# A change to a kernel

A Trainium2 kernel in Tile for eight cores. Each change is traced through the code before it is run; then its result is given, and at the end why.

## The inputs

From the reference program:

~~~python
D_MODEL = 1024
BATCH = 1
SEQ = 1024
DEPTH = 2
DEC_BATCH = 1
DEC_SEQ = 256
PAST_LEN = 128
N_MIXERS = 2
N_ATTN_LAYERS = (DEPTH + 1) // 2
N_SSM_LAYERS = DEPTH // 2
GROUP_PATTERNS = ((128, 1), (512, 4), (2048, 16))
N_ATT_GROUPS = len(GROUP_PATTERNS)
HEADS_PER_GROUP = 16
HEAD_DIM = 64
ATT_WIDTH = HEADS_PER_GROUP * HEAD_DIM
ATT_IN_COLS = N_ATT_GROUPS * 3 * ATT_WIDTH + ATT_WIDTH
ROPE_THETA = 10000.0
SSM_WIDTH = D_MODEL
SSM_GROUP = 16
SSM_GROUPS = SSM_WIDTH // SSM_GROUP
SSM_STATE = 64
SSM_CHUNK = 128
DT_MIN = 0.001
DT_MAX = 0.1
NORM_EPS = 1e-6
kernel_name = "hybrid_dilated_attn_s5_encoder"
~~~

The reference program's inputs, by name, type and shape, before any split over the cores:

~~~text
x_prompt: bfloat16 [1, 1024, 1024]
x_sample: bfloat16 [1, 256, 1024]
attn_norm: bfloat16 [1, 1024]
attn_w_in: bfloat16 [1, 1024, 10240]
attn_w_out: bfloat16 [1, 1024, 1024]
ssm_norm: bfloat16 [1, 1024]
ssm_w_in: bfloat16 [1, 1024, 2048]
ssm_a_re: bfloat16 [1, 2, 64, 64]
ssm_a_im: bfloat16 [1, 2, 64, 64]
ssm_log_step: bfloat16 [1, 2, 64]
ssm_b_re: bfloat16 [1, 2, 64, 64, 16]
ssm_b_im: bfloat16 [1, 2, 64, 64, 16]
ssm_c_re: bfloat16 [1, 2, 64, 16, 64]
ssm_c_im: bfloat16 [1, 2, 64, 16, 64]
ssm_d: bfloat16 [1, 1024]
ssm_w_glu: bfloat16 [1, 1024, 1024]
ssm_b_glu: bfloat16 [1, 1024]
ssm_w_out: bfloat16 [1, 1024, 1024]
final_norm: bfloat16 [1024]
~~~

## The kernel

This version passes the check below. Parts that the changes do not touch are left out, as marked.

~~~python
import math
import numpy as np
import concourse.bass as bass
import concourse.tile as tile
from concourse import mybir
F32 = mybir.dt.float32
BF = mybir.dt.bfloat16
H = mybir.dt.float16
AF = mybir.ActivationFunctionType
ALU = mybir.AluOpType
X = mybir.AxisListType.X
D = 1024
KC = 8
TP, TS = 1024, 256
T = TP + TS
NEG = -1.0e30
ALL8 = ("core_a", "core_b", "hbm")
GROUPS = [list(range(8))]
ET = mybir.EngineType
EPS = 1e-6
def input_shard_spec():
    g = (None, None, ALL8)
    return {
        "x_prompt": (None, ALL8, None),
        "x_sample": (None, ALL8, None),
        "ssm_a_re": g + (None,),
        "ssm_a_im": g + (None,),
        "ssm_log_step": g,
        "ssm_b_re": g + (None, None),
        "ssm_b_im": g + (None, None),
        "ssm_c_re": g + (None, None),
        "ssm_c_im": g + (None, None),
        "ssm_d": (None, ALL8),
    }
class Seg:
    def __init__(self, seq, g):
        self.seq, self.g = seq, g
        self.off = 0 if seq == 0 else TP
        self.S = TP if seq == 0 else TS
        self.dil = (1, 4, 16)[g]
        self.L = self.S // self.dil
        self.banded = self.L >= 128
        if self.banded:
            self.nt = self.L // 128
            self.cols = [(c, t) for c in range(self.dil) for t in range(self.nt)]
            self.vt = []
            for c in range(self.dil):
                b = [0] + list(range(64, self.L, 128)) + [self.L]
                self.vt += [(c, b[i], b[i + 1]) for i in range(len(b) - 1)]
            self.w = min(256, self.L)
            if self.nt == 2:
                self.w = 192
        else:
            self.cols = list(range(self.S // 128))
            self.vt = [(j, 0, 128) for j in self.cols]
            self.w = 128
        self.ncol = len(self.cols)
    def toks(self, ap, c, lo, hi):
        if self.banded:
            return ap[:, self.dil * lo + c:self.dil * (hi - 1) + c + 1:self.dil]
        st = self.ncol
        return ap[:, st * lo + c:st * (hi - 1) + c + 1:st]
    def q(self, ap, col):
        if self.banded:
            c, t = self.cols[col]
            return self.toks(ap, c, 128 * t, 128 * t + 128)
        return self.toks(ap, col, 0, 128)
    def win(self, col):
        if self.banded:
            c, t = self.cols[col]
            lo, hi = max(0, 128 * t - 64), min(self.L, 128 * t + 192)
            return lo, hi, lo - (128 * t - 64)
        return 0, 128, 256 if self.L == 64 else 384
    def k(self, ap, col):
        lo, hi, _ = self.win(col)
        return self.toks(ap, self.cols[col][0] if self.banded else col, lo, hi)
    def blocks(self, col):
        if not self.banded:
            return [(0, 128, col)]
        c, t = self.cols[col]
        lo, hi, _ = self.win(col)
        mid = 128 * t + 64
        base = c * (self.nt + 1)
        return [(0, mid - lo, base + t), (mid - lo, hi - mid, base + t + 1)]
SEGS = {(s, g): Seg(s, g) for s in range(2) for g in range(3)}
def consts():
    c = {}
    inv = 10000.0 ** (-np.arange(0, 64, 2, dtype=np.float64) / 64)
    inv = inv.astype(np.float32)
    ang = np.arange(TP, dtype=np.float32)[:, None] * inv[None, :]
    cs = np.tile(np.concatenate([np.cos(ang).T[:, :512], np.sin(ang).T[:, :512], np.cos(ang).T[:, 512:], np.sin(ang).T[:, 512:]], 1), (4, 1))
    c["cs"] = cs
    p = np.arange(128)[:, None]
    k = np.arange(256)[None, :] - p
    band = np.where((k >= 0) & (k <= 128), 0.0, NEG)
    q = np.arange(128)
    b64 = np.where(q[:, None] % 2 == q[None] % 2, 0.0, NEG)
    b16 = np.where(q[:, None] % 8 == q[None] % 8, 0.0, NEG)
    c["mask"] = np.concatenate([band, b64, b16], 1)
    gf = [np.arange(n)[None, :] // d == p for n, d in ((512, 4), (1024, 8), (256, 2))]
    c["gf"] = np.concatenate(gf, 1)
    ms = [p % d == np.arange(d)[None] for d in (4, 8, 2)]
    c["ms"] = np.concatenate(ms, 1)
    E = np.zeros((128, 8, 240))
    for g in range(8):
        for cc in range(16):
            E[16 * g + cc, g, 112 + cc] = 1
    c["E"] = E.reshape(128, -1)
    nv = np.zeros((2, 17))
    nv[0, :8] = np.arange(7, -1, -1)
    nv[1, :8] = np.arange(8)
    nv[0, 8:] = np.arange(9)
    nv[1, 8:] = np.arange(8, -1, -1)
    kv = np.concatenate([np.arange(128), np.arange(32)])
    sg = np.ones((128, 1))
    sg[:64, 0] = -1
    c["f32s"] = np.concatenate([np.tile(nv.reshape(1, -1), (128, 1)), np.tile(kv[None], (128, 1)), sg,
                                np.full((128, 1), np.pi / 2), np.full((128, 1), EPS)], 1)
    c["bo"] = p % 32 == q[None] % 32
    c["id"] = np.eye(128)
    c["d16"] = np.arange(16)[:, None] == np.arange(128)[None] % 16
    return c
DBG = None
def kernel(tc, ins, outs):
    import ml_dtypes
    nc = tc.nc
    V, A, G, PE, SP = nc.vector, nc.scalar, nc.gpsimd, nc.tensor, nc.sync
    C = consts()
    I32 = mybir.dt.int32
    def dbg(name, t, shape, dt):
        if DBG is not None:
            d = nc.dram_tensor("dbg_" + name, list(shape), dt)
            SP.dma_start(out=d[:], in_=t)
    def load_const(pool, name, dt, q=SP):
        a = C[name].astype({BF: ml_dtypes.bfloat16, H: np.float16, F32: np.float32}[dt])
        t = pool.tile(list(a.shape), dt, name="k_" + name)
        q.dma_start(out=t[:], in_=nc.inline_tensor(a, name="c_" + name)[:, :])
        return t
    def rsqrt(pool, y, x, shape, nm):
        t = pool.tile(shape, F32, name="rt" + nm)[:]
        A.activation(out=y, in_=x, func=AF.Abs_reciprocal_sqrt, scale=1.0 / D, bias=epst)
        V.tensor_scalar(out=x, in0=x, scalar1=1.0 / D, scalar2=EPS, op0=ALU.mult, op1=ALU.add)
        V.tensor_tensor(out=t, in0=y, in1=y, op=ALU.mult)
        V.scalar_tensor_tensor(out=t, in0=t, scalar=-0.5, in1=x, op0=ALU.mult, op1=ALU.mult)
        V.scalar_tensor_tensor(out=y, in0=t, scalar=1.5, in1=y, op0=ALU.add, op1=ALU.mult)
    def tt(e, out, in0, in1, op=ALU.mult):
        e.tensor_tensor(out=out, in0=in0, in1=in1, op=op)
    MAGIC = 12582912.0
    DG = 16
    pid = SP.partition_id()
    from contextlib import ExitStack
    with ExitStack() as es:
        K = es.enter_context(tc.sbuf_pool(name="keep", bufs=1))
        B = es.enter_context(tc.sbuf_pool(name="big", bufs=1))
        xo = K.tile([128, D], BF, name="xo")
        xos = K.tile([32, D], BF, name="xos")
        idb = K.tile([128, 128], BF, name="idb")
        idh = K.tile([128, 128], H, name="idh")
        gTb = K.tile([128, 3, KC], BF, name="gTb")
        gT = K.tile([128, 3, KC], F32, name="gT")
        g1, g2 = gT[:, 0], gT[:, 1]
        fs = K.tile([128, 197], F32, name="fs")
        nvv = fs[:, 0:34].rearrange("p (d n) -> p d n", d=2)
        kv, sgn, hpi, epst = fs[:, 34:194], fs[:, 194:195], fs[:, 195:196], fs[:, 196:197]
        yT = K.tile([128, 8, 160], BF, name="yT")
        yAll = K.tile([128, 8, 160], BF, name="yAll")
        bg = K.tile([128, KC], F32, name="bg")
        zer = K.tile([128, 512], H, name="zer")
        ones = K.tile([128, 128], BF, name="ones")
        def load_vec(i, nm):
            with nc.allow_non_contiguous_dma(reason="small"):
                SP.dma_start(out=gTb[:, i], in_=ins[nm][0, :].rearrange("(k p) -> p k", p=128))
        def cdram(name, dt):
            a = C[name].astype({BF: ml_dtypes.bfloat16, H: np.float16, F32: np.float32}[dt])
            return nc.inline_tensor(a, name="c_" + name)[:, :]
        Wb = K.tile([128, DG, 128], BF, name="Wb")
        Wb2 = K.tile([128, DG, 128], BF, name="Wb2")
        Wc = K.tile([128, DG, 9, 16], BF, name="Wc")
        Wc2 = K.tile([128, DG, 9, 16], BF, name="Wc2")
        M0 = K.tile([128, 8, 128], BF, name="M0")
        ck = K.tile([128, DG, 160], BF, name="ck")
        sk = K.tile([128, DG, 160], BF, name="sk")
        rho = K.tile([128, DG], F32, name="rho")
        xTp = B.tile([128, KC, TP], H, name="xTp", tag="a")
        xTs = B.tile([128, KC, TS], H, name="xTs", tag="a2")
        QK = B.tile([128, 8, T], H, name="QK", tag="b")
        Wall = B.tile([128, KC, 10, 128], BF, name="Wall", tag="c")
        PO = {}
        off = 0
        for key, S_ in SEGS.items():
            PO[key] = (off, S_.ncol, S_.w)
            off += 2 * S_.ncol * S_.w
        Pall = B.tile([128, off], H, name="Pall", tag="p")
        R = B.tile([128, 8192], H, name="R", tag="r")
        def P(s, g):
            o, n, w = PO[s, g]
            return Pall[:, o:o + 2 * n * w].rearrange("p (h n w) -> p h n w", h=2, n=n)
        wsrc = ins["attn_w_in"][0].rearrange("(k p) n -> p k n", p=128)
        QG = {("q", 0): 0, ("q", 1): 1, ("k", 0): 2, ("k", 1): 3, ("q", 2): 4, ("k", 2): 5,
              ("v", 0): 6, ("v", 1): 7, ("v", 2): 8, "z": 9}
        def load_slots(lo, hi):
            for key, i in QG.items():
                if lo <= i < hi:
                    base = 9 * D if key == "z" else (3 * key[1] + "qkv".index(key[0])) * D
                    SP.dma_start(out=Wall[:, :, i, :], in_=wsrc[:, :, bass.ds(pid * 128 + base, 128)])
        def a2a(dst, src):
            with tc.collective(replica_groups=GROUPS, shared_outs=[dst[:]], sems=1) as cc:
                inc = cc.remote_dma_broadcast_einops(dst[:], src[:], remote_sem=cc.sems[0], rearrange="R p S c -> S p R c")
                cc.wait_inc(cc.sems[0], inc, acquire=[dst[:]])
        def load_wt(name, lo, hi, tag):
            t = B.tile([128, KC, hi - lo], BF, name=f"w_{name}{lo}", tag=tag)
            SP.dma_start(out=t[:], in_=ins[name][0].rearrange("(k p) n -> p k n", p=128)[:, :, lo:hi])
            return t
        LW = {}
        def tail_loads():
            LW["wz"] = load_wt("ssm_w_in", D, 2 * D, "b")
            LW["wo"] = load_wt("attn_w_out", 0, D, "a")
            LW["wi"] = load_wt("ssm_w_in", 0, D, "c")
            Ec = LW["Ec"] = B.tile([128, 1920], BF, name="Ec", tag="a2")
            SP.dma_start(out=Ec[:], in_=cdram("E", BF))
        def exchange_y():
            a2a(yAll, yT)
            LW["w2"] = load_wt("ssm_w_out", 0, D, "r")
            wg = LW["wg"] = B.tile([128, KC, D], BF, name="wg", tag="p")
            G.tensor_copy(out=wg[:, 0, 0:1], in_=yAll[:, 0, 0:1])
            SP.dma_start(out=wg[:], in_=ins["ssm_w_glu"][0].rearrange("(k p) n -> p k n", p=128))
        PS = es.enter_context(tc.psum_pool(name="ps1", bufs=1))
        def mm_tile(nm="mm", dt=F32, n=512):
            return PS.tile([128, n], dt, name=nm, tag="mm", bufs=3)
        def st_tile(nm, shape, dt):
            return PS.tile(shape, dt, name=nm, tag="st", bufs=1)
        with tc.sbuf_pool(name="mid", bufs=1) as CT, tc.sbuf_pool(name="att", bufs=1) as AT:
            araw = CT.tile([16, 4, 64], BF, name="araw")
            lsb = CT.tile([128, DG], BF, name="lsb")
            xm = CT.tile([128, KC, 160], H, name="xm", tag="xm")
            Bs = CT.tile([128, 2, DG, 16], BF, name="Bs")
            dT16 = CT.tile([16, 8], BF, name="dT16")
            d16 = CT.tile([16, 128], F32, name="d16")
            cr = CT.tile([128, 2, 3, 64], BF, name="craw")
            mask = AT.tile([128, 512], BF, name="mask")
            gf = AT.tile([128, 1792], BF, name="gf")
            ms = AT.tile([128, 14], F32, name="ms")
            def pall(o, n, dt):
                w = n * (2 if dt in (F32, I32) else 1)
                v = Pall[:, o:o + w]
                return v if dt == H else v.bitcast(dt)
            wvs = []
            def repack(slots, act=False):
                wv = AT.tile([128, KC, 2, 128], BF, name="wv", bufs=2)
                for gg_ in range(2):
                    for hh_ in range(2):
                        c0 = 64 * gg_ + 32 * hh_
                        (A.copy if act else V.tensor_copy)(
                            out=wv[:, :, :, c0:c0 + 32],
                            in_=Wall[:, :, slots[gg_], 64 * hh_:64 * hh_ + 64].rearrange("p k (f c) -> p k f c", f=2))
                wvs.append(wv)
            man = tc.manual_schedule(engines={ET.PE, ET.DVE, ET.Activation, ET.Pool, ET.SP})
            man.__enter__()
            SP.dma_start(out=xo[:], in_=ins["x_prompt"][0])
            SP.dma_start(out=xos[:], in_=ins["x_sample"][0])
            SP.dma_start(out=fs[:], in_=cdram("f32s", F32))
            SP.dma_start(out=idb[:], in_=cdram("id", BF))
            load_vec(0, "attn_norm")
            load_slots(0, 2)
            for i, nm in ((0, "ssm_a_re"), (2, "ssm_a_im")):
                SP.dma_start(out=araw[:, i, :], in_=ins[nm][0].rearrange("d g p -> (d g) p"))
            SP.dma_start(out=lsb[:], in_=ins["ssm_log_step"][0].rearrange("d g -> (d g)").partition_broadcast(128))
            junk, xs, xss = pall(7168, D, BF), pall(5120, D, H), pall(6144, D, H)[0:32]
            ss = CT.tile([128, 2], F32, name="ss")
            rr = CT.tile([128, 2], F32, name="rr")
# ... lines 271 to 286 left out
            for kk in range(2):
# ... lines 288 to 292 left out
                for i in range(4):
# ... lines 294 to 296 left out
                    else:
                        V.tensor_scalar(out=xm[:, k, :], in0=ps[:, 160 * i:160 * i + 160], scalar1=g1[:, k:k + 1], scalar2=None, op0=ALU.mult)
            with tc.collective(replica_groups=GROUPS, shared_outs=[xTp[:], xTs[:]], sems=3) as cc:
                xp4 = xTp[:].rearrange("p k (r t) -> p k r t", t=128)
                xs4 = xTs[:].rearrange("p k (r t) -> p k r t", t=32)
                incs = []
                for i, (dst, src) in enumerate(((xp4[:, 0:4], xm[:, 0:4, 0:128]), (xp4[:, 4:8], xm[:, 4:8, 0:128]), (xs4, xm[:, :, 128:160]))):
                    incs.append(cc.remote_dma_broadcast_einops(dst, src, remote_sem=cc.sems[i], repeat="R p k t -> S p k R t"))
                for i, dst in enumerate((xp4[:, 0:4], xp4[:, 4:8], xs4)):
                    cc.wait_inc(cc.sems[i], incs[i], acquire=[dst])
            G.memset(R[:, 0:1], 0.0)
            G.memset(mask[:, 0:1], 0.0)
            G.memset(Wall[:, 0, 2:10, 0], 0.0)
            G.memset(gf[:, 0:1], 0.0)
            SP.dma_start(out=R[:, 0:2048], in_=cdram("cs", H))
            load_slots(2, 4)
            load_slots(4, 6)
            SP.dma_start(out=mask[:], in_=cdram("mask", BF))
            load_slots(6, 8)
            with nc.allow_non_contiguous_dma(reason="small"):
                for i, (a_, b_) in enumerate((("ssm_b_re", "ssm_b_im"), ("ssm_b_im", "ssm_b_re"))):
                    for hh, nm in enumerate((a_, b_)):
                        SP.dma_start(out=Bs[64 * hh:64 * hh + 64, i], in_=ins[nm][0].rearrange("d g p c -> p (d g) c"))
                SP.dma_start(out=dT16[:], in_=ins["ssm_d"][0].rearrange("(g c) -> c g", c=16))
            for d in range(2):
                for i, nm in enumerate(("ssm_c_re", "ssm_c_im", "ssm_c_re")):
                    SP.dma_start(out=cr[:, d, i, :], in_=ins[nm][0, d].rearrange("g c p -> (g c) p"))
            SP.dma_start(out=d16[:], in_=cdram("d16", F32))
            load_slots(8, 10)
            load_vec(1, "ssm_norm")
            load_vec(2, "ssm_b_glu")
            SP.dma_start(out=gf[:], in_=cdram("gf", BF))
            SP.dma_start(out=ms[:], in_=cdram("ms", F32))
            repack((0, 1))
            for i in (0, 2):
                V.tensor_copy(out=araw[:, i + 1, :], in_=araw[:, i, :])
            are = CT.tile([128, DG], F32, name="are")
            aim = CT.tile([128, DG], F32, name="aim")
            for i, t in enumerate((are, aim)):
                ps = st_tile("pa", [128, 16], BF)
                PE.transpose(ps[:], araw[:, 2 * i:2 * i + 2, :].rearrange("p a b -> p (a b)"), idb[0:16, 0:16])
                V.tensor_copy(out=t[:], in_=ps[:])
            dt_ = CT.tile([128, DG], F32, name="dt")
            A.activation(out=dt_[:], in_=lsb[:], func=AF.Exp)
            ldr = CT.tile([128, DG], F32, name="ldr")
            tt(V, ldr[:], are[:], dt_[:])
            ldi = CT.tile([128, DG], F32, name="ldi")
            tt(V, ldi[:], aim[:], dt_[:])
            def frac(dst, src, shape, nm, t=None, e=V):
                if t is None:
                    t = CT.tile(shape, F32, name="fr" + nm)[:]
                e.tensor_scalar(out=t, in0=src, scalar1=MAGIC, scalar2=-MAGIC, op0=ALU.add, op1=ALU.add)
                tt(e, dst, src, t, ALU.subtract)
            turns = CT.tile([128, DG], F32, name="turns")
            V.tensor_scalar(out=turns[:], in0=ldi[:], scalar1=1.0 / (2 * math.pi), scalar2=None, op0=ALU.mult)
            frac(turns[:], turns[:], [128, DG], "a")
            turn8 = CT.tile([128, DG], F32, name="turn8")
            V.tensor_scalar(out=turn8[:], in0=turns[:], scalar1=8.0, scalar2=None, op0=ALU.mult)
            frac(turn8[:], turn8[:], [128, DG], "b")
            TW = 6.283185
            def trig(dst_c, dst_s, arg, shape, nm, t, e=V):
                frac(arg, arg, shape, nm, t, e)
                A.activation(out=dst_s, in_=arg, func=AF.Sin, scale=TW)
                A.activation(out=arg, in_=arg, func=AF.Abs)
                A.activation(out=dst_c, in_=arg, func=AF.Sin, scale=-TW, bias=hpi)
            pw_m = CT.tile([128, DG, 17], F32, name="pw_m", tag="u2")
            pw_a = CT.tile([128, DG, 17], F32, name="pw_a", tag="u1")
# ... lines 364 to 369 left out
            pr = CT.tile([128, DG, 17], F32, name="pr")
            pi = CT.tile([128, DG, 17], F32, name="pi")
            trig(pr[:], pi[:], pw_a[:], [128, DG, 17], "p", pall(0, 272, F32).rearrange("p (g k) -> p g k", k=17))
            t1 = CT.tile([128, DG], F32, name="t1")
            t2 = CT.tile([128, DG], F32, name="t2")
            den = CT.tile([128, DG], F32, name="den")
# ... lines 376 to 385 left out
            def chirp(d):
                karg, t, d8 = kargs[d]
                V.tensor_scalar(out=t, in0=karg, scalar1=MAGIC, scalar2=-MAGIC, op0=ALU.add, op1=ALU.add)
                tt(G, karg, karg, t, ALU.subtract)
                A.activation(out=sk[:, d8], in_=karg, func=AF.Sin, scale=TW)
                A.activation(out=karg, in_=karg, func=AF.Abs)
                A.activation(out=ck[:, d8], in_=karg, func=AF.Sin, scale=-TW, bias=hpi)
            chirp(0)
            repack((2, 3), True)
            BLK = ((0, 512), (512, 512), (1024, 256))
            last = {"n": 0}
            def xk(k, o, n):
                return xTp[:, k, o:o + n] if o < TP else xTs[:, k, o - TP:o - TP + n]
# ... lines 399 to 414 left out
            def proj(pt, wv, f, o, n, ks):
                for k in ks:
                    PE.matmul(pt[:, 0:n], wv[:, k, f, :], xk(k, o, n), start=(k == 0), stop=(k == KC - 1))
            def proj_rope(wv, outs_):
                for o, n in BLK:
                    for f in range(2):
                        pt = mm_tile()
                        for k in range(KC):
                            PE.matmul(pt[:, 0:n], wv[:, k, f, :], xk(k, o, n), start=(k == 0), stop=(k == KC - 1))
                            if k < KC - 1:
                                yield n
                        rope(f, pt, o, n, outs_)
                        yield n
            nat = AT.tile([128, 3, 10, 2, 2], F32, name="nat")
            stA = AT.tile([128, 80], F32, name="stA")
            stB = AT.tile([128, 3, 80], BF, name="stB")
            stD = AT.tile([128, 2, 80], F32, name="stD")
            SO = {(0, 1): (0, 32, 8), (0, 2): (32, 64, 8), (1, 1): (64, 72, 2), (1, 2): (72, 80, 2)}
            def stv(t, s, g):
                a, b, n = SO[s, g]
                return t[..., a:b].rearrange("p (q h c) -> p q h c", h=2, c=n)
            def stat(s, g, col, q, h):
                if g == 0:
                    return nat[:, 0, 8 * s + col, q, h:h + 1]
                return stv(stA[:], s, g)[:, q, h, col:col + 1]
            scb = [PS.tile([128, 2, 256], F32, name="sc", tag="sc", bufs=4) for _ in range(4)]
            def quad(tiles):
                todo = []
                last["q"] = last.get("q", 1) ^ 1
                for f in range(2):
                    for i, (s, g, h, col) in enumerate(tiles):
                        S_ = SEGS[s, g]
# ... lines 447 to 462 left out
            VT = {}
            def values(g):
                for s in range(2):
                    S_ = SEGS[s, g]
                    nv = len(S_.vt)
                    vt = AT.tile([128, nv, 128], H, name=f"V{s}{g}")
# ... lines 469 to 472 left out
                    for lst, m in ((full, 128), (half, 64)):
                        for b0 in range(0, len(lst), 4):
                            part = lst[b0:b0 + 4]
                            ps = mm_tile()
                            for jj, i in enumerate(part):
                                for k in range(KC):
                                    PE.matmul(ps[0:m, jj * 128:(jj + 1) * 128], S_.toks(x_[:, k, :], *S_.vt[i]),
# ... lines 480 to 489 left out
            sz = AT.tile([128, T], H, name="sz")
            def gate():
                for o, n in BLK:
                    ps = mm_tile()
                    for k in range(KC):
                        PE.matmul(ps[:, 0:n], Wall[:, k, 9, :], xk(k, o, n), start=(k == 0), stop=(k == KC - 1))
                        yield n
                    A.activation(out=sz[:, o:o + n], in_=ps[:, 0:n], func=AF.Tanh, scale=0.5)
                    V.scalar_tensor_tensor(out=sz[:, o:o + n], in0=sz[:, o:o + n], scalar=1.0, in1=ps[:, 0:n], op0=ALU.add, op1=ALU.mult)
            def advance(gen, cols):
                n = 0
                while n < cols:
                    c = next(gen, None)
                    if c is None:
                        return
                    n += c
            ALL = 10 ** 9
            qa = [(0, 0, 128)]
            p3 = [mm_tile() for _ in range(3)]
            for ks in (range(4), range(4, 8)):
                for pt, f, o in zip(p3, (0, 1, 0), (0, 0, 512)):
                    proj(pt, wvs[0], f, o, 512, ks)
            rope(0, p3[0], 0, 512, qa)
# ... lines 513 to 524 left out
            nr = CT.tile([128, DG], F32, name="nr")
            ni = CT.tile([128, DG], F32, name="ni")
# ... lines 527 to 529 left out
            fr = CT.tile([128, DG], F32, name="fr")
            fi = CT.tile([128, DG], F32, name="fi")
# ... lines 532 to 542 left out
            repack((4, 5), True)
            from itertools import chain
            sh = [128, DG, 16]
            def bc(t):
                return t[:].unsqueeze(2).to_broadcast(sh)
            Bb1 = CT.tile(sh, F32, name="Bb1")
            Bb2 = CT.tile(sh, F32, name="Bb2")
            u1 = CT.tile(sh, F32, name="u1", tag="u1")
            u2 = CT.tile(sh, F32, name="u2", tag="u2")
# ... lines 552 to 557 left out
            Bbb = CT.tile(sh, BF, name="Bbb")
            G.tensor_copy(out=Bbb[:], in_=Bb1[:])
            Cs = CT.tile([128, 2, DG, 16], F32, name="Cs")
# ... lines 561 to 563 left out
                    def ctr(d=d, i=i):
                        ps = st_tile("pc", [128, 128], BF)
                        PE.transpose(ps[:], cr[:, d, i:i + 2, :].rearrange("p a b -> p (a b)"), idb[:])
                        A.activation(func=AF.Copy, out=Cs[:, i, 8 * d:8 * d + 8, :], in_=ps[:].rearrange("p (g c) -> p g c", c=16))
# ... lines 568 to 571 left out
            def power_tables():
                y2_ = CT.tile([128, DG, 8], F32, name="y2_")
                G.tensor_scalar(out=y2_[:], in0=pi[:, :, 0:8], scalar1=sgn, scalar2=None, op0=ALU.mult)
                x1_ = CT.tile([128, DG, 9], F32, name="x1_")
                G.tensor_scalar(out=x1_[:], in0=pr[:, :, 8:17], scalar1=sgn, scalar2=-1.0, op0=ALU.mult, op1=ALU.mult)
                s4, s5 = [128, 4, 8, 16], [128, 4, 9, 16]
                for q in range(4):
                    d4 = slice(4 * q, 4 * q + 4)
                    wt = CT.tile(s5, F32, name="wt", tag="wt")[:, :, 0:8]
                    wu = CT.tile(s5, F32, name="wu", tag="wu")[:, :, 0:8]
                    wtb = CT.tile([128, 4, 128], BF, name=f"wtb{q}")
# ... lines 583 to 585 left out
                    def tr(d4=d4, wtb=wtb):
                        ps = st_tile("pw", [128, 512], BF)
                        for i in range(4):
                            PE.transpose(ps[:, 128 * i:128 * i + 128], wtb[:, i, :], idb[:])
                        pv4 = ps[:].rearrange("p (g x) -> p g x", x=128)
                        A.activation(func=AF.Copy, out=Wb[:, d4, :], in_=pv4)
                        G.tensor_copy(out=Wb2[:, d4, 0:64], in_=Wb[:, d4, 64:128])
                        G.tensor_scalar(out=Wb2[:, d4, 64:128], in0=Wb[:, d4, 0:64], scalar1=-1.0, scalar2=None, op0=ALU.mult)
                    midt.append(tr)
                    vt_ = CT.tile(s5, F32, name="vt_", tag="wt")
                    vu = CT.tile(s5, F32, name="vu", tag="wu")
# ... lines 597 to 610 left out
            dTf = CT.tile([16, 8], F32, name="dTf")
            V.tensor_copy(out=dTf[:], in_=dT16[:])
            Kc = CT.tile([16, 8, 240], BF, name="Kc", tag="xm")
            k0 = CT.tile([16, 8, 16], F32, name="k0")
# ... lines 615 to 643 left out
            GF = {(0, 1): (0, 4, 0), (0, 2): (512, 8, 4), (1, 1): (1536, 2, 12), (1, 2): (1536, 2, 12)}
            F = R[:, 0:3840].rearrange("p (g t) -> p g t", g=3)
            def weights():
# ... lines 647 to 651 left out
                for s in range(2):
                    nT = 8 if s == 0 else 2
                    for g in (1, 2):
# ... lines 655 to 664 left out
                        tmp = AT.tile([128, 32, 8], F32, name="fwt", bufs=2)[:, 0:4 * nT, 0:nd]
# ... lines 666 to 668 left out
                bmin = AT.tile([128, 10, 2], F32, name="bmin")
                tt(V, bmin[:], nat[:, 0, :, 0, :], nat[:, 1, :, 0, :], ALU.min)
                tt(V, bmin[:], bmin[:], nat[:, 2, :, 0, :], ALU.min)
                ef = AT.tile([128, 3, 10, 2], F32, name="ef")
# ... lines 673 to 676 left out
                dd = AT.tile([128, 3, 10, 2], F32, name="dd")
                tt(V, dd[:], ef[:], nat[:, :, :, 1, :])
                den = AT.tile([128, 10, 2], F32, name="den_")
# ... lines 680 to 682 left out
                fh = AT.tile([128, 3, 10, 2], H, name="fh")
# ... lines 684 to 687 left out
                fl += [[(g, t) for g in range(3)] for t in (8, 9)]
                for k, lst in enumerate(fl):
                    ps = OB["F"][:] if k % 2 else st_tile("F", [128, 512], F32)[:]
                    for n, (g, t) in enumerate(lst):
                        for h in range(2):
                            PE.matmul(ps[64 * h:64 * h + 64, 128 * n:128 * n + 128], fh[:, g, t, h:h + 1].to_broadcast([128, 64]), idh[:],
# ... lines 694 to 725 left out
            def zero_bank(b_):
                PE.matmul(b_, zer[:, 0:128], zer[:], start=True, stop=False, skip_group_check=True)
            OB = {}
# ... lines 729 to 745 left out
            for s, g in ((0, 0), (0, 1), (1, 0), (1, 1), (1, 2), (0, 2)):
                    S_ = SEGS[s, g]
# ... lines 748 to 751 left out
            def flip(i):
                s, g, m, part = batches[i]
                ps = scb[i % 2][:].rearrange("p a b -> p (a b)").bitcast(H).rearrange("p (a h q) -> p a h q", a=4, h=2)
                for jj, (col, co, w, vi) in enumerate(part):
                    for h in range(2):
                        PE.transpose(ps[0:m, jj, h, :], P(s, g)[:, h, col, co:co + w], idh[:])
                PT = AT.tile([128, 4, 2, 128], H, name="PT", bufs=3)
# ... lines 759 to 764 left out
            def attend(i, PT, only=None):
                s, g, m, part = batches[i]
                S_ = SEGS[s, g]
                for jj, (col, co, w, vi) in enumerate(part):
                    if s == 1:
                        pieces = [(ob[0], lambda a: S_.q(a, col), 0, 128)]
# ... lines 771 to 782 left out
                if only is None and (i + 1 == len(batches) or batches[i + 1][0:2] != (s, g)):
                    for b_, o_ in enumerate(ob):
                        todo.append((g, 2 if s else b_, o_, 256 if s else 512))
            wgen = weights()
# ... lines 787 to 792 left out
            for i in range(len(batches)):
                PT = flip(i)
# ... lines 795 to 819 left out
            for j in range(8):
                SP.dma_start(out=M0[16 * j:16 * j + 16, :, :], in_=Kc[:, :, (7 - j) * 16:(7 - j) * 16 + 128])
            exchange_y()
            dbg("M0", M0[:], [128, 8, 128], BF)
# ... lines 824 to 826 left out
        with tc.sbuf_pool(name="ph2", bufs=1) as P2, \
# ... lines 828 to 833 left out
            def pt():
                last["b"] += 1
                return ring[(last["b"] - 1) % len(ring)]
            def v3(ps, n):
                return ps[:, 0:160 * n].rearrange("p (a t) -> p a t", t=160)
            def clear(ps, n=512):
                PE.matmul(ps[:, 0:n], zer[:, 0:128], zer[:, 0:n], start=True, stop=False, skip_group_check=True)
            def hold(ps, n):
                for _ in range(n):
                    PE.matmul(ps[:], zer[:, 0:128], zer[:], start=True, stop=True, skip_group_check=True)
            warm = P2.tile([128, 2], F32, name="warm")
            A.activation(out=warm[:, 0:1], in_=ones[:, 0:1], func=AF.Abs_reciprocal_sqrt)
            x1h = P2.tile([128, 8, 128], BF, name="x1h")
            x1l = P2.tile([128, 8, 128], BF, name="x1l")
            x1s = P2.tile([128, 8, 32], F32, name="x1s")
            xg = P2.tile([128, 8, 160], BF, name="xg")
            sq = P2.tile([128, 8, 160], BF, name="sq")
            xb = [pt() for _ in range(3)]
            for ps, (a, b) in zip(xb, N3):
                clear(ps)
                for n in range(a, b):
# ... lines 855 to 858 left out
            hold(pss, 4)
            for ps, (a, b) in zip(xb, N3):
                for n in range(a, b):
                    c0 = 160 * (n - a)
# ... lines 863 to 867 left out
            uS = P2.tile([128, 8, 160], BF, name="uS")
            uA = P2.tile([128, 8, 160], BF, name="uA")
            sz2 = P2.tile([128, 8, 160], BF, name="sz2")
            rB = P2.tile([128, 160], F32, name="rB")
            sB = P2.tile([128, 160], F32, name="sB")
            rb_t = P2.tile([128, 160], F32, name="rb_t")
            def project(w_, a, b):
                ps = pt()
                for n in range(a, b):
                    c0 = 160 * (n - a)
                    for k in range(KC):
                        PE.matmul(ps[:, c0:c0 + 160], w_[:, k, 128 * n:128 * n + 128], xg[:, k, :], start=(k == 0), stop=(k == KC - 1))
                return ps
            def rb3(a, b):
                return rB[:].unsqueeze(1).to_broadcast([128, b - a, 160])
            ub = [pt() for _ in N3]
            for p_, (a, b) in zip(ub, N3):
                clear(p_, 160 * (b - a))
            for ka, kb in N3:
                for p_, (a, b) in zip(ub, N3):
                    for n in range(a, b):
                        c0 = 160 * (n - a)
# ... lines 890 to 899 left out
            A.activation(out=warm[:, 1:2], in_=rB[:, 0:1], func=AF.Gelu_apprx_tanh)
            for ps, (a, b) in zip(ub, N3):
                tt(V, uS[:, a:b], v3(ps, b - a), rb3(a, b))
            a2a(uA, uS)
            for ps, (a, b) in zip(xb, N3):
                A.activation(out=x1h[:, a:b], in_=v3(ps, b - a)[:, :, 0:128], func=AF.Copy)
                A.activation(out=x1s[:, a:b], in_=v3(ps, b - a)[:, :, 128:160], func=AF.Copy)
                tt(V, x1l[:, a:b], v3(ps, b - a)[:, :, 0:128], x1h[:, a:b], ALU.subtract)
            def gate2(ps, a, b):
                zf = R2.tile([128, 480], F32, name="zf", bufs=1)
                zv = zf[:, 0:160 * (b - a)]
                tt(V, v3(zf, b - a), v3(ps, b - a), rb3(a, b))
                th = R2.tile([128, 480], F32, name="th", bufs=1)
                A.activation(out=th[:, 0:160 * (b - a)], in_=zv, func=AF.Tanh, scale=0.5)
                V.scalar_tensor_tensor(out=sz2[:, a:b].rearrange("p a b -> p (a b)"), in0=th[:, 0:160 * (b - a)], scalar=1.0, in1=zv, op0=ALU.add, op1=ALU.mult)
# ... lines 915 to 918 left out
            rt = P2.tile([128, DG, 160], F32, name="rt")
            G.tensor_copy(out=rt[:], in_=rho[:].unsqueeze(2).to_broadcast([128, DG, 160]))
            h1 = P2.tile([128, DG, 160], BF, name="h1")
            h2 = P2.tile([128, DG, 160], BF, name="h2")
# ... lines 923 to 927 left out
            U = P2.tile([128, 8, 160], BF, name="U")
# ... lines 929 to 933 left out
                        rs = slice(32 * rt_, 32 * rt_ + 32)
                        PE.matmul(tl[rt_][:, 0:160], E3[rs, g, 112 - 16 * j:240 - 16 * j], uflat[rs, j, :], start=(j == 0), stop=(j == 7), tile_position=(32 * rt_, 0))
                for rt_ in range(4):
                    g = 2 * rt_ + half
                    pv_ = tl[rt_][:, 0:160].rearrange("p (r k) -> p r k", k=20)
                    for o_, i_ in ((U[:, g, 0:128].rearrange("p (r k) -> p r k", k=16), pv_[:, :, 0:16]),
                                   (U[:, g, 128:160].rearrange("p (r k) -> p r k", k=4), pv_[:, :, 16:20])):
                        if rt_ % 2:
                            A.activation(out=o_, in_=i_, func=AF.Copy)
                        else:
                            V.tensor_copy(out=o_, in_=i_)
            Y = P2.tile([128, 8, 160], BF, name="Y")
            order = [0, 2, 4, 6, 1, 3, 5, 7]
            stg = {}
            def drive(g):
                dgs = slice(g, g + 9, 8)
                pp = [pt(), pt()]
                for i, w in ((1, Wb2), (0, Wb)):
                    PE.matmul(pp[i][:, 0:160], w[:, g, :], U[:, g, :], start=True, stop=True, skip_group_check=True)
                    PE.matmul(pp[i][:, 160:288], w[:, 8 + g, :], U[:, g, 0:128][:, ::-1], start=True, stop=True, skip_group_check=True)
                    PE.matmul(pp[i][:, 288:320], w[:, 8 + g, :], U[:, g, 128:160][:, ::-1], start=True, stop=True, skip_group_check=True)
                s2 = R2.tile([128, 2, 160], BF, name="s2", bufs=3)
                A.activation(out=s2[:], in_=v3(pp[1], 2), func=AF.Copy)
                s1 = R2.tile([128, 2, 160], BF, name="s1", bufs=3)
                A.activation(out=s1[:], in_=v3(pp[0], 2), func=AF.Copy)
                m2 = R2.tile([128, 2, 160], BF, name="m2", bufs=3)
                tt(G if g % 4 in (2, 3) else V, m2[:], s2[:], sk[:, dgs, :])
                m1 = R2.tile([128, 2, 160], BF, name="m1", bufs=3)
                tt(V, m1[:], s1[:], ck[:, dgs, :])
                stg[g] = (m1, m2)
            def combine2(g):
                m1, m2 = stg[g]
                pa = pt()
                for i, m in enumerate((m1, m2)):
                    PE.matmul(pa[:, 0:320], idb[:], m[:].rearrange("p a b -> p (a b)"), start=(i == 0), stop=(i == 1))
                stg[g] = pa
            def scan(g):
                dgs = slice(g, g + 9, 8)
                pa = stg[g]
                gg = R2.tile([128, 2, 160], BF, name="gg", bufs=3)
                for d in range(2):
                    V.tensor_tensor_scan(out=gg[:, d, :], data0=rt[:, 8 * d + g, :], data1=pa[:, 160 * d:160 * d + 160], initial=0.0, op0=ALU.mult, op1=ALU.add)
                tt(V, h1[:, dgs, 1:160], gg[:, :, 0:159], ck[:, dgs, 0:159])
                tt(G, h2[:, dgs, 1:160], gg[:, :, 0:159], sk[:, dgs, 0:159])
                for t in (h1, h2):
                    G.memset(t[:, dgs, 128:129], 0.0)
            def emit(g):
                ps = pt()
                PE.matmul(ps[:, 0:160], M0[:, g, :], U[:, g, :], start=True, stop=False, skip_group_check=True)
                for hh, wc in ((h1, Wc), (h2, Wc2)):
                    PE.matmul(ps[:, 0:160], wc[:, g, 1:9, :].rearrange("p a b -> p (a b)"), hh[:, g, :], start=False, stop=False, skip_group_check=True)
                    wb_ = wc[:, 8 + g, 0:8, :].rearrange("p a b -> p (a b)")
                    PE.matmul(ps[:, 0:128], wb_, hh[:, 8 + g, 0:128][:, ::-1], start=False, stop=False, skip_group_check=True)
                    PE.matmul(ps[:, 128:160], wb_, hh[:, 8 + g, 128:160][:, ::-1], start=False, stop=(hh is h2), skip_group_check=True)
                A.activation(out=Y[:, g, :], in_=ps[:, 0:160], func=AF.Gelu_apprx_tanh)
            glS = P2.tile([128, 8, 160], BF, name="glS")
            glA = P2.tile([128, 8, 160], BF, name="glA")
            gj = glS[:].rearrange("p r (k j) -> p j r k", j=8)
            def gather_y(g):
                for i2 in range(2):
                    for rt_ in range(4):
                        i = 2 * rt_ + i2
                        rs = slice(32 * rt_, 32 * rt_ + 32)
                        PE.matmul(tl[rt_][:, 160 * i2:160 * i2 + 160], E3[rs, i, 112 - 16 * g:240 - 16 * g], Y[rs, g, :], start=False, stop=False,
                                  skip_group_check=True, tile_position=(32 * rt_, 0))
            held = []
            def keep(i):
                zb[i] = project(wz, *N3[i])
                hold_bank()
            def hold_bank():
                k_ = (last["b"] - 1) % len(ring)
                held.append(ring.pop(k_))
                last["b"] = k_
            def free_banks():
                last["b"] %= len(ring)
                ring[last["b"]:last["b"]] = held
                last["b"] += len(held)
                del held[:]
            for i in range(11):
                if i < 8:
                    drive(order[i])
                if i == 2:
                    keep(1)
                if i == 4:
                    keep(2)
                if 1 <= i < 9:
                    combine2(order[i - 1])
                    scan(order[i - 1])
                if i == 8:
                    tl = []
                    for _ in range(4):
                        tl.append(pt())
                        hold_bank()
                    for t in tl:
                        clear(t, 320)
                if i >= 3:
                    emit(order[i - 3])
                    if i >= 9:
                        for q in range(5) if i == 9 else (i - 5,):
                            gather_y(order[q])
            gather_y(order[6])
            gather_y(order[7])
            for rt_ in range(4):
                pv = v3(tl[rt_], 2)
                for o_, i_ in ((gj[:, 2 * rt_:2 * rt_ + 2, :, 0:16], pv[:, :, 0:128].rearrange("p a (r k) -> p a r k", k=16)),
                               (gj[:, 2 * rt_:2 * rt_ + 2, :, 16:20], pv[:, :, 128:160].rearrange("p a (r k) -> p a r k", k=4))):
                    if rt_ % 2:
                        A.activation(out=o_, in_=i_, func=AF.Copy)
                    else:
                        V.tensor_copy(out=o_, in_=i_)
            a2a(glA, glS)
            for i in (1, 2):
                gate2(zb[i], *N3[i])
            free_banks()
            px2 = [pt(), pt()]
            for p_ in px2:
                clear(p_)
            for i, xx in enumerate((x1h, x1l)):
                for n in range(8):
                    PE.matmul(px2[n // 4][:, 128 * (n % 4):128 * (n % 4) + 128], xx[:, n, 0:128], idb[:], start=False, stop=False, skip_group_check=True)
            FP = B.tile([128, 8192], BF, name="FP", tag="c")
            fnb, fin, fins, junk2 = FP[:, 0:1024], FP[:, 1280:2304], FP[:, 2304:2560], FP[:, 2560:3584]
            finsA = FP[:, 4096:6144].rearrange("p (r f) -> p r f", r=8)
            SP.dma_start(out=fnb, in_=ins["final_norm"][:].partition_broadcast(128))
            fnT = P2.tile([128, KC], BF, name="fnT")
            with nc.allow_non_contiguous_dma(reason="small"):
                SP.dma_start(out=fnT[:], in_=ins["final_norm"][:].rearrange("(k p) -> p k", p=128))
            vv = sq
            for a, b in N3:
                V.scalar_tensor_tensor(out=sz2[:, a:b].rearrange("p a b -> p (a b)"), in0=sz2[:, a:b].rearrange("p a b -> p (a b)"), scalar=0.25,
                                       in1=glA[:, a:b].rearrange("p a b -> p (a b)"), op0=ALU.mult, op1=ALU.mult)
            for a, b in N3:
                ps = pt()
                for n in range(a, b):
                    c0 = 160 * (n - a)
                    for k in range(KC):
                        PE.matmul(ps[:, c0:c0 + 160], wg[:, k, 128 * n:128 * n + 128], glA[:, k, :], start=(k == 0), stop=(k == KC - 1))
                for n in range(a, b):
                    c0 = 160 * (n - a)
                    th = R2.tile([128, 160], F32, name="th2")
                    A.activation(out=th[:], in_=ps[:, c0:c0 + 160], func=AF.Tanh, scale=0.5, bias=bg[:, n:n + 1])
                    V.scalar_tensor_tensor(out=vv[:, n, :], in0=th[:], scalar=1.0, in1=sz2[:, n, :], op0=ALU.add, op1=ALU.mult)
            A.activation(out=warm[:, 1:2], in_=vv[:, 7, 0:1], func=AF.Abs_reciprocal_sqrt, scale=0.0, bias=ones[:, 0:1])
            def out_k(k, hf):
                PE.matmul(px2[hf][:], vv[:, k, 0:128], w2[:, k, 512 * hf:512 * hf + 512], start=False, stop=(k == 7), skip_group_check=True)
            for k in range(5):
                for hf in range(2):
                    out_k(k, hf)
            for hf in (1, 0):
                for k in range(5, 8):
                    out_k(k, hf)
            pxs = pt()
            for n in range(8):
                for k in range(KC):
                    PE.matmul(pxs[:, 32 * n:32 * n + 32], w2[:, k, 128 * n:128 * n + 128], vv[:, k, 128:160], start=(k == 0), stop=(k == 7))
            ss2 = P2.tile([128, 4], F32, name="ss2")
            nt = P2.tile([128, 4], F32, name="nt")
            A.activation(out=junk2[:, 0:512], in_=px2[1][:], func=AF.Square, accum_out=ss2[:, 1:2])
            A.activation(out=junk2[:, 512:1024], in_=px2[0][:], func=AF.Square, accum_out=ss2[:, 0:1])
            V.tensor_scalar(out=ss2[:, 1:2], in0=ss2[:, 1:2], scalar1=1.0 / D, scalar2=EPS, op0=ALU.mult, op1=ALU.add)
            A.activation(out=nt[:, 0:1], in_=ss2[:, 0:1], func=AF.Abs_reciprocal_sqrt, scale=1.0 / D, bias=ss2[:, 1:2])
            V.scalar_tensor_tensor(out=ss2[:, 0:1], in0=ss2[:, 0:1], scalar=1.0 / D, in1=ss2[:, 1:2], op0=ALU.mult, op1=ALU.add)
            def newton(y, x, t):
                tt(V, t, y, y)
                V.scalar_tensor_tensor(out=t, in0=t, scalar=-0.5, in1=x, op0=ALU.mult, op1=ALU.mult)
                V.scalar_tensor_tensor(out=y, in0=t, scalar=1.5, in1=y, op0=ALU.add, op1=ALU.mult)
            newton(nt[:, 0:1], ss2[:, 0:1], nt[:, 1:2])
            finA = B.tile([128, 8, D], BF, name="finA", tag="b")
            for hf in range(2):
                V.scalar_tensor_tensor(out=fin[:, 512 * hf:512 * hf + 512], in0=px2[hf][:], scalar=nt[:, 0:1], in1=fnb[:, 512 * hf:512 * hf + 512], op0=ALU.mult, op1=ALU.mult)
            x2s = P2.tile([128, 8, 32], F32, name="x2s")
            sqs = P2.tile([128, 8, 32], BF, name="sqs")
            fT = P2.tile([128, 8, 32], BF, name="fT")
            rs = P2.tile([128, 3, 32], F32, name="rs")
            tt(V, x2s[:], pxs[:, 0:256].rearrange("p (n t) -> p n t", t=32), x1s[:], ALU.add)
            A.activation(out=sqs[:], in_=x2s[:], func=AF.Square)
            tt(V, x2s[:], x2s[:], fnT[:].unsqueeze(2).to_broadcast([128, 8, 32]))
            psb = pt()
            for n in range(8):
                PE.matmul(psb[:, 0:32], ones[:], sqs[:, n, :], start=(n == 0), stop=(n == 7))
            A.activation(out=rs[:, 0], in_=psb[:, 0:32], func=AF.Abs_reciprocal_sqrt, scale=1.0 / D, bias=epst)
            V.tensor_scalar(out=rs[:, 1], in0=psb[:, 0:32], scalar1=1.0 / D, scalar2=EPS, op0=ALU.mult, op1=ALU.add)
            newton(rs[:, 0], rs[:, 1], rs[:, 2])
            tt(V, fT[:], x2s[:], rs[:, 0].unsqueeze(1).to_broadcast([128, 8, 32]))
            psc = pt()
            for n in range(8):
                c = n // 2
                PE.matmul(psc[32 * c:32 * c + 32, 128 * (n % 2):128 * (n % 2) + 128], fT[:, n, :], idb[:], start=True, stop=True,
                          skip_group_check=True, tile_position=(0, 32 * c))
            V.tensor_copy(out=fins, in_=psc[:, 0:256])
            with tc.collective(replica_groups=GROUPS, shared_outs=[finA[:], finsA], sems=3) as cc:
                dsts = (finA[:, :, 0:512], finA[:, :, 512:1024], finsA)
                srcs = (fin[:, 0:512], fin[:, 512:1024], fins)
                incs = [cc.remote_dma_broadcast_einops(d_, s_, remote_sem=cc.sems[i], repeat="R p f -> S p R f") for i, (d_, s_) in enumerate(zip(dsts, srcs))]
                for i, d_ in enumerate(dsts):
                    cc.wait_inc(cc.sems[i], incs[i], acquire=[d_])
            o0 = outs[0][0].rearrange("(r p) d -> p r d", p=128)
            for hf in range(2):
                SP.dma_start(out=o0[:, :, 512 * hf:512 * hf + 512], in_=finA[:, :, 512 * hf:512 * hf + 512])
            for c in range(4):
                A.dma_start(out=outs[1][0].rearrange("(r p) d -> p r d", p=32)[:, :, 256 * c:256 * c + 256], in_=finsA[32 * c:32 * c + 32])
        man.__exit__(None, None, None)
~~~

## The check

Each version is built for the chip and then run in the instruction-level simulator with its race detector on. The run must end, and the outputs must be finite and agree with the reference within bounds. A version can fail by a data race, a semaphore race, a deadlock, NaN or inf, wrong values, a read of memory that it has not written, or a refusal by the build. The simulator fills memory that was never written with NaN and refuses most reads of bytes that still belong to an earlier tile. Tile gives a tile its slot at its first write; tiles of one tag take their slots in the order in which the code first writes them, while other ready work may be reordered; a deadlock over slots is found when the kernel is built.

## Change 1, to the kernel above

~~~diff
--- before.py
+++ after.py
@@ -2,6 +2,8 @@
 import numpy as np
 import concourse.bass as bass
 import concourse.tile as tile
+from concourse.libnrt import PhysicalAddress, get_dma_mask_from_physical
+from concourse.replica_groups import logical_to_physical_core_id
 from concourse import mybir
 F32 = mybir.dt.float32
 BF = mybir.dt.bfloat16
@@ -1121,15 +1123,23 @@
                 PE.matmul(psc[32 * c:32 * c + 32, 128 * (n % 2):128 * (n % 2) + 128], fT[:, n, :], idb[:], start=True, stop=True,
                           skip_group_check=True, tile_position=(0, 32 * c))
             V.tensor_copy(out=fins, in_=psc[:, 0:256])
+            man.__exit__(None, None, None)
             with tc.collective(replica_groups=GROUPS, shared_outs=[finA[:], finsA], sems=3) as cc:
                 dsts = (finA[:, :, 0:512], finA[:, :, 512:1024], finsA)
                 srcs = (fin[:, 0:512], fin[:, 512:1024], fins)
-                incs = [cc.remote_dma_broadcast_einops(d_, s_, remote_sem=cc.sems[i], repeat="R p f -> S p R f") for i, (d_, s_) in enumerate(zip(dsts, srcs))]
-                for i, d_ in enumerate(dsts):
-                    cc.wait_inc(cc.sems[i], incs[i], acquire=[d_])
-            o0 = outs[0][0].rearrange("(r p) d -> p r d", p=128)
-            for hf in range(2):
-                SP.dma_start(out=o0[:, :, 512 * hf:512 * hf + 512], in_=finA[:, :, 512 * hf:512 * hf + 512])
-            for c in range(4):
-                A.dma_start(out=outs[1][0].rearrange("(r p) d -> p r d", p=32)[:, :, 256 * c:256 * c + 256], in_=finsA[32 * c:32 * c + 32])
-        man.__exit__(None, None, None)
+                for arm in tc.SwitchCoreId([ET.Pool]):
+                    rank, first = arm.logical % 8, arm.logical - arm.logical % 8
+                    here = PhysicalAddress.from_phys(logical_to_physical_core_id(arm.logical, arm.node_id_4))
+                    to = PhysicalAddress.from_phys(logical_to_physical_core_id(first, arm.node_id_4))
+                    for i, (d_, s_) in enumerate(zip(dsts, srcs)):
+                        cc.remote_dma(d_[:, rank], s_, remote_sem=cc.sems[i], pid=to.pnc, routing_id=to.rid,
+                                      dma_engine_mask=get_dma_mask_from_physical(here.phys, to.phys))
+                    if rank == 0:
+                        for i, d_ in enumerate(dsts):
+                            cc.wait_inc(cc.sems[i], 4 * 16 + 4 * 8, acquire=[d_])
+            with tc.If(pid == 0):
+                o0 = outs[0][0].rearrange("(r p) d -> p r d", p=128)
+                for hf in range(2):
+                    SP.dma_start(out=o0[:, :, 512 * hf:512 * hf + 512], in_=finA[:, :, 512 * hf:512 * hf + 512])
+                for c in range(4):
+                    SP.dma_start(out=outs[1][0].rearrange("(r p) d -> p r d", p=32)[:, :, 256 * c:256 * c + 256], in_=finsA[32 * c:32 * c + 32])
~~~

### Trace

1. The diff, hunk by hunk.
 - Imports: `PhysicalAddress`, `get_dma_mask_from_physical`, `logical_to_physical_core_id`.
 - `man.__exit__` moves from the end of the kernel to just after the copy into `fins`.
 - The three `remote_dma_broadcast_einops` calls become `cc.remote_dma(d_[:, rank], s_, ...)` inside `for arm in tc.SwitchCoreId([ET.Pool])`, aimed at core `first`. They use `cc.sems[0..2]`.
 - The waits become `cc.wait_inc(cc.sems[i], 4 * 16 + 4 * 8, ...)`, under `if rank == 0`.
 - The output stores move under `tc.If(pid == 0)`. The four `outs[1]` stores move from the Activation queue to SP.
 - No tile, tag or PSUM bank is added.

2. Shapes. `finA` is [128, 8, 1024], so `finA[:, :, 0:512][:, rank]` is [128, 512], and `fin[:, 0:512]` is [128, 512]. For i = 1 the columns are 512:1024 on both sides. `finsA` is [128, 8, 256] and `finsA[:, rank]` is [128, 256], the shape of `fins`. All are BF. Rank 0 fills row 0, rank 3 row 3 and rank 7 row 7, so the eight writes per destination are disjoint. On core 0 the eight ranks and two halves cover all 8 × 1024 columns of `finA`, and the eight ranks cover all 2048 of `finsA`.

3. Row order. Does row r mean the same token block as before? The old pattern `"R p f -> S p R f"` placed the source rank in the R axis. The new code indexes that axis with `arm.logical % 8`. The store reads `(r p) d -> p r d` with p=128, so r is the token block of 128. The input is sharded over ALL8 and the weights are cut with `pid * 128`, the same numbering, provided logical and partition ids agree. With `GROUPS = [list(range(8))]`, `first` is 0 for all eight cores, and `pid == 0` names the receiver. The order holds on that numbering.

4. Source data before the send. `fin` halves are written by the two `V.scalar_tensor_tensor` instructions, and `fins` by `V.tensor_copy(out=fins, in_=psc[:, 0:256])`. Each is traced before the arms and read there as `s_`. Tile adds the semaphore for a read after a write. In FP, `fin` is columns 1280:2304, `fins` 2304:2560 and `finsA` 4096:6144. A peer's write into `finsA` therefore never meets `fin`, `fins` or `fnb`.

5. Destination bytes on core 0. `finA` has tag "b" and takes the slot of `wz`, whose last reads are the `project(wz, ...)` matmuls. Can a fast peer write before core 0 has finished those reads? The tiles remain named in `shared_outs=[finA[:], finsA]`, and the collective's ready signals are what peers wait for. The removed broadcast took its permission from the same context. The plain `remote_dma` sits inside that `with`, so the declaration covers the destination. `finsA` lies in tag "c", whose earlier tile `wi` is read by the first projection, and `fnb` and `fin` were already written into that slot. This closes with the `shared_outs` line.

6. Semaphore counts. Three semaphores, one per destination, each receive one transfer from each of eight cores, the receiver's own included. The wait is 4 × 16 + 4 × 8 = 96. The Trainium skill states that a DMA counts its engines as they finish and that only the full count means the data has landed. A trn2 chip is two dies of four cores. If the mask holds 16 engines for the receiver's four die mates and 8 for the four cores of the other die, the total is 96, and nothing short of all eight transfers meets it. A smaller real total would hang; a larger one would let the wait pass early. The printed lines do not show the mask's width. The constant matches the four-and-four split, and the mask is computed per pair, so nothing printed contradicts it.

7. Waits that went with the removed block. All cores used to wait three times; now ranks 1 to 7 wait for no arrival. Does anything there read `finA`? The only reads are the stores, under `tc.If(pid == 0)`. On those cores nothing arrives, and nothing consumes the semaphores. On rank 0 each `wait_inc` carries `acquire=[d_]`, so the SP stores depend on all three destinations. Since the switch names Pool alone, Pool both issues and waits: rank 0 issues its three sends first and then waits, and every other arm only sends. No circular wait forms.

8. The conditional stores. `pid` came from `SP.partition_id()`, and the block holds only SP instructions, since the `outs[1]` stores left the Activation queue. The four chunks take `finsA[32 * c:32 * c + 32]`, columns 256c to 256c+255. For n = 2c and 2c+1, `psc` placed 128-column pieces on partitions 32c, so column 256c + 128(n % 2) is 128n. The mapping is unchanged. Six stores write disjoint DRAM regions, so their order does not matter.

9. Moving `man.__exit__`. Are PE, DVE and Activation instructions left outside the schedule? After the copy into `fins` only Pool sends and SP stores remain, and Tile tracks their dependencies whether manual order is on or off. Pool and SP have no other unfinished work that these could overtake without a data dependency. The enclosing pools close afterwards. This ends without a hazard.

10. Outputs on cores 1 to 7. Those `outs` are no longer written. If the comparison read every core's copy, it would meet unwritten NaN. The printed check only says that outputs must be finite and agree; it does not say whose copy is read. Every core formerly wrote an identical full result, so core 0's copy is complete. This stays open as a risk, without a printed line that makes it a failure.

11. Weighing. No certain fault follows from the printed lines. The riskiest new access is the peers' write into `finA` and `finsA` on core 0. It is closed by `shared_outs` before and by the 96-count wait with `acquire` after. The remaining doubts are the mask's engine count, which would give a hang, and the seven unwritten output copies, which would give NaN. The forecast is that the version passes, with moderate confidence.

Verdict before the run: it passes the check (chance of passing: 61 in 100).

### Result

The version passed the check.

## Why change 1 passed

A near version read memory that it had not written, or went out of bounds:

~~~text
concourse.bass_interp.WorkerFailure: Worker process crashed during simulation: 2 (exit code 1), 6 (exit code 1)
Worker 2 raised RuntimeError: Attempt to read data for sbuf tensor FP_2531 (id: 205) accessed memory that's potentially conflicting with
- w_ssm_w_in0_1325 (line 213, id: 112)
(The other workers' errors are in this exception's `raised`, and on stderr.)
~~~

From that version to this one:

~~~diff
--- before.py
+++ after.py
@@ -1138,7 +1138,8 @@
                         for i, d_ in enumerate(dsts):
                             cc.wait_inc(cc.sems[i], 4 * 16 + 4 * 8, acquire=[d_])
-            o0 = outs[0][0].rearrange("(r p) d -> p r d", p=128)
-            for hf in range(2):
-                SP.dma_start(out=o0[:, :, 512 * hf:512 * hf + 512], in_=finA[:, :, 512 * hf:512 * hf + 512])
-            for c in range(4):
-                A.dma_start(out=outs[1][0].rearrange("(r p) d -> p r d", p=32)[:, :, 256 * c:256 * c + 256], in_=finsA[32 * c:32 * c + 32])
+            with tc.If(pid == 0):
+                o0 = outs[0][0].rearrange("(r p) d -> p r d", p=128)
+                for hf in range(2):
+                    SP.dma_start(out=o0[:, :, 512 * hf:512 * hf + 512], in_=finA[:, :, 512 * hf:512 * hf + 512])
+                for c in range(4):
+                    SP.dma_start(out=outs[1][0].rearrange("(r p) d -> p r d", p=32)[:, :, 256 * c:256 * c + 256], in_=finsA[32 * c:32 * c + 32])
~~~

After the change only core 0 receives data: each arm sends to `to`, built from `first`, so `finA` and `finsA` are filled there and nowhere else. The place that could break most easily is the output stores, which every core runs in the same program. `with tc.If(pid == 0):` keeps cores 1 to 7 from reading bytes no one sent them.

The near version lacks that line. Workers 2 and 6 crashed; worker 2 read `FP_2531` where bytes still belonged to `w_ssm_w_in0_1325`. FP and that weight share tag "c". The read is a store of `finsA`, `FP[:, 4096:6144]`: the other parts of FP that are read, `fnb`, `fin` and `fins`, are written locally, and that range is not. The diff also moves the four `outs[1]` stores from the Activation queue to SP, which by itself would not fill that range. In the passing kernel before the change, the broadcast filled `finsA` on all eight cores.

On core 0 the stores are after the join. `cc.wait_inc` only announces a count; the stores, reading buffers named in `acquire=`, wait for the largest total over the arms, 4 * 16 + 4 * 8 = 96. The rule that a read of an earlier tile's bytes is refused comes from the check and the message. A chip would store stale bytes on cores 1 to 7 in the near version; not run.

The trace in hindsight. The forecast was right. Step 7 decided it: "The only reads are the stores, under `tc.If(pid == 0)`."

Step 7 is false in "rank 0 issues its three sends first and then waits" and "Pool both issues and waits": without `block_collective=True`, `cc.wait_inc` executes nothing on Pool; the SP stores wait. Its "nothing consumes the semaphores" is false too: on cores 1 to 7 the join pads the counts by 96, and the end of the kernel waits for every announced count. With that padding the stores of the near version did not hang there but went on to read.

The numbers recount: 64 + 32 = 96, 8 × 256 = 2048, and 256c + 128(n % 2) = 128n. Step 6 guessed the mask widths. Step 5's reads of `wi` rest on left-out lines. The pass settles step 10: unwritten outputs on cores 1 to 7 did not fail the check. It also settles that 96 was met, so step 6's hang did not occur.

To carry over. When a broadcast to all cores becomes a send to one, check that every later read of the destination is confined to the receiving core, because the others still hold an earlier tile's bytes there.
